# A change to a kernel

A Trainium2 kernel in raw Bass. Each change is traced through the code before it is run; then its result is given, and at the end why.

## The inputs

From the reference program:

~~~python
D_MODEL = 1024
BATCH = 1
SEQ = 256
DEPTH = 2
DEC_BATCH = 8
DEC_SEQ = 1
PAST_LEN = 2048
PAGE_SIZE = 128
N_RET_LAYERS = (DEPTH + 1) // 2
N_HG_LAYERS = DEPTH // 2
RET_HEADS = 4
RET_DK = D_MODEL // RET_HEADS
RET_DV = 2 * D_MODEL // RET_HEADS
RET_QK = RET_HEADS * RET_DK
RET_V = RET_HEADS * RET_DV
HG_EXPAND = 128
HG_HEADS = D_MODEL // HG_EXPAND
HG_DK = HG_EXPAND
HG_DV = D_MODEL // HG_HEADS
HG_W = HG_HEADS * HG_DK
D_FF = 2816
N_EXPERTS = 8
TOP_K = 2
D_FF_EXPERT = 3584
CHUNK = 64
ROPE_THETA = 10000.0
NORM_EPS = 1e-6
GN_EPS = 1e-5
kernel_name = "retnet_hgrn2_hybrid_moe_step"
F32 = jnp.float32
_drawn_inputs = setup_inputs
def setup_inputs(seed: int = 0) -> dict:
    key = jax.random.key(seed)
    ks = jax.random.split(key, 24)
    nrm = lambda k, shape, s: jax.random.normal(k, shape, F32) * s
    d = D_MODEL
    return {
        "x_prompt": nrm(ks[0], (BATCH, SEQ, d), 1.0),
        "x_sample": nrm(ks[1], (DEC_BATCH, DEC_SEQ, d), 1.0),
        "state_retention": nrm(ks[2], (N_RET_LAYERS, DEC_BATCH, RET_HEADS, RET_DK, RET_DV), 0.1),
        "state_hgrn": nrm(ks[3], (N_HG_LAYERS, DEC_BATCH, HG_HEADS, HG_DK, HG_DV), 0.5),
        "norm_mix_g": 1.0 + nrm(ks[4], (DEPTH, d), 0.02),
        "norm_ffn_g": 1.0 + nrm(ks[5], (DEPTH, d), 0.02),
        "final_norm_g": 1.0 + nrm(ks[6], (d,), 0.02),
        "ret_w_in": nrm(ks[7], (N_RET_LAYERS, d, 2 * RET_QK + 2 * RET_V), d ** -0.5),
        "ret_gn_g": 1.0 + nrm(ks[8], (N_RET_LAYERS, RET_V), 0.02),
        "ret_w_out": nrm(ks[9], (N_RET_LAYERS, RET_V, d), RET_V ** -0.5),
        "hg_w_in": nrm(ks[10], (N_HG_LAYERS, d, 4 * HG_W), d ** -0.5),
        "hg_lb_param": 1.0 + nrm(ks[11], (DEPTH, HG_W), 0.1),
        "hg_norm_g": 1.0 + nrm(ks[12], (N_HG_LAYERS, HG_HEADS * HG_DV), 0.02),
        "hg_w_out": nrm(ks[13], (N_HG_LAYERS, HG_HEADS * HG_DV, d), (HG_HEADS * HG_DV) ** -0.5),
        "ffn_w_gate": nrm(ks[14], (N_RET_LAYERS, d, D_FF), d ** -0.5),
        "ffn_w_up": nrm(ks[15], (N_RET_LAYERS, d, D_FF), d ** -0.5),
        "ffn_w_down": nrm(ks[16], (N_RET_LAYERS, D_FF, d), D_FF ** -0.5),
        "moe_router": nrm(ks[17], (N_HG_LAYERS, d, N_EXPERTS), d ** -0.5),
        "moe_w_gate": nrm(ks[18], (N_HG_LAYERS, N_EXPERTS, d, D_FF_EXPERT), d ** -0.5),
        "moe_w_up": nrm(ks[19], (N_HG_LAYERS, N_EXPERTS, d, D_FF_EXPERT), d ** -0.5),
        "moe_w_down": nrm(ks[20], (N_HG_LAYERS, N_EXPERTS, D_FF_EXPERT, d), D_FF_EXPERT ** -0.5),
    }
def setup_inputs(seed=0):
    import zlib
    import numpy as np
    out = dict(_drawn_inputs(seed))
    spreads = {}
    factors = {}
    for name, (base, spread) in spreads.items():
        noise = np.random.default_rng([zlib.crc32(name.encode()), seed]).standard_normal(out[name].shape)
        drawn = base * np.exp(spread * noise) if base else spread * noise
        out[name] = __import__('jax').numpy.asarray(drawn.astype(out[name].dtype))
    for name, factor in factors.items():
        out[name] = (out[name] * factor).astype(out[name].dtype)
    return out
~~~

## The kernel

This version passes the check below. Parts that the changes do not touch are left out, as marked.

~~~python
from contextlib import ExitStack
import numpy as np
import concourse.bass as bass
from concourse import mybir
ALU = mybir.AluOpType
ACT = mybir.ActivationFunctionType
F32 = mybir.dt.float32
F32R = mybir.dt.float32r
I32 = mybir.dt.int32
U32 = mybir.dt.uint32
AX = mybir.AxisListType
P = 128
D = 1024
KD = D // P
NP_ = 256
NS = 8
NT = NP_ + NS
# ... lines 18 to 32 left out
HI_SLOT = 4
MOE_SLOT = (0, 3, 5, 6, 1, 2, 4, RING)
MRING = len(MOE_SLOT)
FPL = 4
UNITS = 6
TG = C // 32
HALF = FE // 2
GW = HALF // 4
HB = HALF // P
EXPERT = tuple((kind, h, z) for h in range(2) for kind in ("g", "u") for z in range(4)) + \
    tuple(("d", h, z) for h in range(2) for z in range(4))
EP = len(EXPERT)
# ... lines 45 to 51 stand in the diff
    _at += _w
NCONST = _at
FIRST = CONST["cos"][0]
def constants():
    c = np.zeros((P, NCONST), np.float32)
    def put(name, v):
        a, b = CONST[name]
        c[:v.shape[0], a:b] = v.reshape(v.shape[0], -1)
    f = np.float32
    half = RDK // 2
    inv = np.power(f(10000.0), -np.arange(half, dtype=f) / f(half)).astype(f)
    pos = np.concatenate([np.arange(NP_), PAST + np.zeros(NS)]).astype(f)
    ang = (pos[None, :] * inv[:, None]).astype(f)
    put("cos", np.cos(ang))
    put("sin", np.sin(ang))
    lg = np.log1p(-np.exp2(-5.0 - np.arange(RH)))
    s, t = np.arange(P)[:, None], np.arange(P)[None, :]
    scale = RDK ** -0.5
    dm = np.zeros((P, RH, 2, P))
    for h in range(RH):
        dm[:, h, 0] = np.where(t >= s, np.exp(np.maximum(t - s, 0) * lg[h]), 0.0) * scale
        dm[:, h, 1] = np.exp((t + P - s) * lg[h]) * scale
    put("dmask", dm.astype(f))
    do = np.zeros((P, 2, RH))
    for st in range(2):
        for h in range(RH):
            do[:, st, h] = np.exp((NP_ - 1 - st * P - np.arange(P)) * lg[h]) * scale
    put("dout", do.astype(f))
    sel = np.zeros((P, NS), f)
    for b in range(NS):
        for k in range(2):
# ... lines 83 to 89 stand in the diff
    put("col_hg", np.broadcast_to(np.eye(2, 32) / P, (P, 2, 32)).astype(f))
    hs = np.zeros((P, NS), f)
    rs = np.zeros((P, 8, P), f)
    for j in range(8):
        hs[32 * (j % 4) + j // 4, j] = 1
        rs[32 * (j % 4) + j // 4, j] = 1
    put("hsel", hs)
    put("rowsel", rs)
    put("ltri", (s < t).astype(f))
    put("slot", np.broadcast_to(np.arange(1, C + 1), (P, C)).astype(f))
    put("exp8", np.broadcast_to(np.arange(8), (P, 8)).astype(f))
    va = np.ones((P, 3), f)
    va[NS:, 2] = 0
    put("valid", va)
    put("reset", np.broadcast_to((np.arange(NP_) % CHUNK != 0), (P, NP_)).astype(f))
    lv = np.zeros((P, 7, P), f)
# ... lines 106 to 108 left out
    put("lvl", lv)
    put("place", 1 + np.arange(P) % 32)
    put("eps", np.broadcast_to(np.array([NEPS, GEPS]), (P, 2)).astype(f))
    return c
GAMMA = [float(np.float32(1.0 - 2.0 ** (-5 - h))) for h in range(RH)]
# ... lines 114 to 124 left out
    return [h for h in range(RH) if TURN_TILE[h] == t]
HG_STEP = (0, 1, 2, 3, 5, 6, 8, 9, 10, 11)
HG_LEVEL = (None, 8, 7, 0, 1, 2, 3, 4, 5, 6)
HG_TILE = [("hi", i) for i in range(8)] + [("hg", i) for i in range(8)]
HUNITS = 3
def products_after(t):
    return [p for p in range(len(HG_STEP)) if HG_STEP[p] == t]
def fills():
    order = []
    add = order.append
    for j in range(4):
# ... lines 136 to 141 stand in the diff
        nonlocal n
        add(((kind, i), n % 4))
        n += 1
    m = 0
    def ret_tile(kind, i):
        nonlocal m
        add(((kind, i), m % 3))
        m += 1
    def retention_fills(t):
        h, j = min(t // 8, RH), t % 8 if t < 8 * RH else t - 8 * RH
        ret_tile(*(("qk", QK_TILES[h][j]) if h < RH and j < 4 else ("v", 4 * h + j - 4) if h < RH else ("g", j)))
# ... lines 153 to 168 left out
                add((("orow", p // 4), 3))
            for u in (2 * p, 2 * p + 1):
                add((("vb", u), 6 + u % 2))
        for g in turns_after(t):
            add((("sot", g), 5))
    for t in range(8 * RH + 16):
        retention_fills(t)
    for h in range(RH):
        add((("mu", h), (4, 5, 7, 6)[h]))
    add((("var", 0), 4))
    for h in range(RH):
# ... lines 180 to 191 stand in the diff
    for i in range(8):
        tile("hq", i)
    for t in range(16):
        add((HG_TILE[t], t % 2))
        if 1 <= t <= 9:
            add((("itr", t - 1), (t - 1) % 2))
        if t == 10:
            add((("srow", 0), 0))
        if 1 <= t <= 8:
            add((("ib", 0, t - 1), 3))
            add((("ib", 1, t - 1), 2))
# ... lines 203 to 233 left out
def hybrid_step(nc, ins, outs):
    FILL, BANKS = fills()
    with ExitStack() as ctx:
        def sb(name, shape, dt=F32, scope=ctx):
            return scope.enter_context(nc.sbuf_tensor(name, shape, dt))
        def sem(name):
            return ctx.enter_context(nc.semaphore(name))
# ... lines 241 to 244 left out
        with ExitStack() as mixers:
            ring = sb("ring", [P, RING * PIECE], scope=mixers)
            x_mem = sb("xT", [P, KD * NT], scope=mixers)
            arena = sb("arena", [P, 14256], scope=mixers)
            h_mem = sb("hT", [P, KD * NT], scope=mixers)
            std = sb("std", [P, NT], scope=mixers)
            rstd = sb("rstd", [P, NT], scope=mixers)
        with ExitStack() as swiglu:
# ... lines 253 to 255 left out
            sb("xT_in_swiglu", [P, KD * NT], scope=swiglu)
            hid_lo_mem = sb("hidden_low", [P, 16 * NT], F32R, scope=swiglu)
            h_parts = sb("h_parts", [P, 2 * KD * NT], F32R, scope=swiglu)
            hid_hi_mem = sb("hidden_high", [P, FT * NT], F32R, scope=swiglu)
        with ExitStack() as projections:
            sb("ring_in_projections", [P, N_SLOT * PIECE], scope=projections)
            n_lo_mem = sb("normed_low", [P, KD * NT], F32R, scope=projections)
            sb("ring_rest_in_projections", [P, (RING - N_SLOT) * PIECE - KD * NT], scope=projections)
            sb("xT_in_projections", [P, KD * NT], scope=projections)
# ... lines 265 to 268 left out
            n_hi_mem = sb("normed_high", [P, KD * NT], F32R, scope=projections)
# ... lines 270 to 274 left out
        earena = sb("expert_arena", [P, 9776])
        ps = ctx.enter_context(nc.psum_tensor("ps", [P, 8, 512], F32))
        def piece(s):
            return ring[:, s * PIECE:(s + 1) * PIECE]
        def cc(name):
            a, b = CONST[name]
            return cst[:, a:b]
        ident, ones = cc("ident"), cc("ones")
        cos, sin = cc("cos"), cc("sin")
        dmask = cc("dmask").rearrange("p (h t) -> p h t", h=RH)
        dout = cc("dout").rearrange("p (s h) -> p s h", s=2)
        col_gn = cc("col_gn").rearrange("p (h m) -> p h m", h=2)
        col_hg = cc("col_hg").rearrange("p (h m) -> p h m", h=2)
        rowsel = cc("rowsel").rearrange("p (h m) -> p h m", h=8)
        lvl = cc("lvl").bitcast(I32).rearrange("p (l m) -> p l m", l=7)
        eps_n, eps_g = cc("eps")[:, 0:1], cc("eps")[:, 1:2]
        def part(tensor, a, *shape):
            n = int(np.prod(shape))
# ... lines 293 to 298 left out
        xT = part(x_mem, 0, KD, NT)
        hT = part(h_mem, 0, KD, NT)
        scratch = (HI_SLOT + 1) * PIECE
        n_hi = part(n_hi_mem, 0, KD, NT)
        n_lo = part(n_lo_mem, 0, KD, NT)
        o_hi = part(o_hi_mem, 0, 16, NT)
        o_lo = part(o_lo_mem, 0, 16, NT)
        oH_hi = part(o_hi_mem, 0, KD, NT)
        oH_lo = n_hi
        x_in = part(arena, 0, 3, D)
        vrow = part(arena, 3 * D, P)
# ... lines 310 to 322 left out
        spare = N_SLOT * PIECE + KD * NT
# ... lines 324 to 329 left out
        h_hi = part(h_parts, 0, KD, NT)
        h_lo = part(h_parts, KD * NT, KD, NT)
# ... lines 332 to 336 left out
        sq_at = [part(arena, 4224, KD, NT), hT, part(arena, 4224, KD, NT)]
        fw_hi = part(ring_lo[HI_SLOT], 0, FPL, D)
# ... lines 339 to 345 left out
        i_tok = part(arena, 10496, 2, D)
# ... lines 347 to 352 left out
        zeros = part(ring, scratch + 7168, 1, D)
# ... lines 354 to 365 left out
        x_tok = part(earena, 0, 3, D)
        h_tok = part(earena, 3072, 3, D)
# ... lines 368 to 370 left out
        y_out = part(cst, CONST["ones"][0], TG, 512)
# ... lines 372 to 375 left out
        xe = part(xe_mem, 0, KD, C)
        g_group = part(hide_mem, 384, 1, 256)
        hide = [part(hide_mem, h * HB * C, HB, C) for h in range(2)]
        squares_at = [h_tok[:, 0, :], xe_mem[:, 0:D], hide_mem[:, 0:D]]
# ... lines 380 to 408 left out
        oab = part(earena, RB + 184, 2, 3, 8)
        mm_ = part(earena, RB + 232, 3, 8)
        rk = part(earena, RB + 256, 4, 8)
        r1 = part(earena, RB + 288, 2, 3, 8)
        va = part(earena, RB + 336, 2, 3)
        vt = part(earena, RB + 344, 2, 3)
        rowf = part(earena, RB + 352, 2, 3)
        rowi = earena[:, RB + 360:RB + 366].bitcast(U32).rearrange("p (a b) -> p a b", a=2)
        red3 = part(earena, RB + 484, 3)
        fsum = part(earena, RB + 488, 3)
        frs = part(earena, RB + 492, 3)
# ... lines 420 to 425 stand in the diff
        s_rot = sem("rotation_loaded")
        s_c2 = sem("further_constants_loaded")
        pad_zero = sem("q_pad_cleared")
        q_pad_ok = sem("q_pad_ready")
        k_smp_ok = sem("sample_k_ready")
        s_v = sem("vectors_loaded")
        bank_full = [sem(f"bank_full{b}") for b in range(8)]
        bank_free = [sem(f"bank_free{b}") for b in range(8)]
        arrived = [sem(f"piece_arrived{s}") for s in range(DRING)]
        moe_arrived = [sem(f"expert_piece_arrived{s}") for s in range(MRING)]
        lb_in = sem("bound_shifted")
# ... lines 437 to 516 left out
        def bank(name, parts=P):
            return ps[0:parts, FILL[name][0], :]
        def filled(eng, name):
            b, k = FILL[name]
            eng.wait_ge(bank_full[b], k + 1)
        def frees(ins, name):
            ins.then_inc(bank_free[FILL[name][0]], 1)
        def freed(eng, name):
            b, k = FILL[name]
            eng.wait_ge(bank_free[b], k + 1)
# ... lines 527 to 574 left out
        F0 = len(blocks)
# ... lines 576 to 612 left out
        def block_closes(n):
            return blocks[n][7] + blocks[n][8] == DEPTH.get(blocks[n][0][0], KD)
# ... lines 615 to 621 left out
        def moe_source(e, kind, h, z):
            if kind == "d":
                rows = ins["moe_w_down"][0][bass.ds(e, 1), HALF * h:HALF * h + HALF, :]
                return rows.rearrange("e (p j) n -> p e (j n)", p=P)[:, :, PIECE * z:PIECE * z + D * moe_blocks(kind, z)]
            w = moe_g if kind == "g" else moe_u
            return w[:, bass.ds(e, 1), 2 * z:2 * z + 2, HALF * h:HALF * h + HALF]
        def moe_dest(kind, t, z):
            if kind == "d":
                return moe_piece(t)[:, 0:D * moe_blocks(kind, z)].rearrange("p (e n) -> p e n", e=1)
# ... lines 631 to 719 left out
        def _(pool):
# ... lines 721 to 748 left out
            pool.dma_start(y_scr[:, :].rearrange("(t p) d -> p t d", p=P),
                           zeros.to_broadcast([P, nz, D])).then_inc(zero_stored, 16)
# ... lines 751 to 786 left out
        def _(act):
# ... lines 788 to 792 left out
                act.wait_ge(act_step, steps[0])
            act.dma_start(x_in[:, 0:2, :], ins["x_prompt"][0].rearrange("(t p) d -> p t d", p=P)).then_inc(s_x, 16)
            act.dma_start(x_in[0:NS, 2, :], ins["x_sample"].rearrange("b s d -> (b s) d")).then_inc(s_x, 16)
            act.dma_start(cst[:, 0:FIRST], ins["consts"][:, 0:FIRST]).then_inc(s_c, 16)
            for src, r, n in ((ins["norm_mix_g"].rearrange("l (k p) -> (l k) p", p=P), VEC["mix"], 16),
                              (ins["norm_ffn_g"].rearrange("l (k p) -> (l k) p", p=P), VEC["ffn"], 16),
                              (ins["ret_gn_g"].rearrange("l (k p) -> (l k) p", p=P), VEC["gn"], 16),
                              (ins["hg_norm_g"].rearrange("l (k p) -> (l k) p", p=P), VEC["hgn"], 8),
                              (ins["hg_lb_param"].rearrange("l (k p) -> (l k) p", p=P), VEC["lb"], 16)):
                act.dma_start(vrow[r:r + n, :], src).then_inc(s_v, 16)
            def gain_high(n, hi, k):
                A.activation(hi[:, k, :], xT[:, k, :], ACT.Copy, scale=vec[:, GAIN[n] + k:GAIN[n] + k + 1])\
# ... lines 805 to 810 stand in the diff
            def high_part(n):
                if blocks[n][1] == ("rwq", 0) and blocks[n][2] == 0:
                    act.wait_ge(first_arrived, 16)
                else:
                    act.wait_ge(arrived[where[blocks[n][1]]], need[blocks[n][1]])
                if n >= FPL:
                    consumed(act, n - FPL)
                A.copy(block_hi(n), block_raw(n)).then_inc(fw_hi_ok, 1)
            def ahead(name):
                for n in blocks_of(name):
                    if n + FPL < NB:
                        high_part(n + FPL)
            act.wait_ge(s_c, 16)
            for j in (2, 3):
                filled(act, ("xt", j))
                frees(A.copy(xT[:, 4 * (j % 2):4 * (j % 2) + 4, P:2 * P],
                             bank(("xt", j)).rearrange("p (a t) -> p a t", a=4)), ("xt", j))
                for i in (0, 4, 5, 2) if j == 2 else (1, 3):
                    freed(act, ("xt", i))
                if j == 3:
                    high_part(0)
                for k in range(4 * (j % 2), 4 * (j % 2) + 4):
                    gain_high(0, n_hi, k)
            for c in range(4):
                square(0, c)
            for n in range(1, FPL):
# ... lines 837 to 842 stand in the diff
                    i = 4 * h + j - 4
                    ahead(("v", i))
                else:
                    ahead(("g", j))
                    freed(act, ("g", j))
                    A.activation(gT[:, j, :], gT[:, j, :], ACT.Silu).then_inc(g_silu, 1)
                if t == 0:
                    root(0)
                g = h - 1
                if h and j == 1:
                    act.wait_ge(s_c2, 16)
                    filled(act, ("kdt", g))
# ... lines 855 to 860 left out
                if h and j in (2, 3):
                    z = j - 2
                    filled(act, ("o", g, z))
                    frees(A.copy(oT[:, 4 * g + 2 * z:4 * g + 2 * z + 2, 0:NP_],
                                 bank(("o", g, z)).rearrange("p (a t) -> p a t", a=2)), ("o", g, z))
                if h and j == 4:
                    act.wait_ge(s_store, 16 * g) if g else None
                    for z in range(2):
                        filled(act, ("st", g, z))
                        frees(A.copy(s_out[:, 512 * z:512 * z + 512], bank(("st", g, z))), ("st", g, z))
                    freed(act, ("st", g, 1))
                    act.dma_start(ret_pout[g], s_out.rearrange("p (k e) -> p k e", k=2)).then_inc(s_store, 16)
                for p_ in pairs_after(t):
                    hd = p_ // 4
                    if p_ % 4 == 3:
# ... lines 876 to 878 left out
                        frees(A.copy(o_rows, bank(("orow", hd))), ("orow", hd))
# ... lines 880 to 894 left out
                    A.activation(sqg[0], oT[:, 4 * h:4 * h + 4, :], ACT.Square).then_inc(sq_ok, 1)
            filled(act, ("var", 0))
            frees(A.activation(std[:, :], bank(("var", 0))[:, 0:NT], ACT.Sqrt, bias=eps_g), ("var", 0))
            for h in range(RH):
                freed(act, ("rs", h))
                A.copy(o_hi[:, 4 * h:4 * h + 4, :], oT[:, 4 * h:4 * h + 4, :]).then_inc(o_hi_ok, 1)
            for i in range(8):
                ahead(("wo", i))
                freed(act, ("wo", i))
                gain_high(1, h_hi, i)
                if i % 2:
# ... lines 906 to 911 stand in the diff
                if kind == "fg":
                    freed(act, ("fg", i))
                    A.activation(sg[:, i % 2, :], sg[:, i % 2, :], ACT.Silu).then_inc(gs_ok, 1)
                if kind == "fu":
                    act.wait_ge(hid_full, i + 1)
                    A.copy(hid_hi[:, i, :], hid[:, i % 2, :]).then_inc(hid_hi_ok, 1)
                if kind == "fd" and block_closes(n) and i == 2:
                    act.wait_ge(lb_in, 1)
                    A.activation(lbt[:, 1:3, :], lbt[:, 1:3, :], ACT.Exp).then_inc(lb_exp, 1)
                if kind == "fd" and block_closes(n):
                    freed(act, ("fd", i))
                    gain_high(2, n_hi, i)
# ... lines 924 to 929 stand in the diff
                freed(act, ("hf", h))
                A.activation(hf[:, h, :], hf[:, h, :], ACT.Sigmoid).then_inc(f_sig, 1)
            act.wait_ge(f_ok, 8)
            A.activation(hf[:, :, 0:NP_], hf[:, :, 0:NP_], ACT.Ln).then_inc(logf_ok, 1)
            def exponential(p):
                act.wait_ge(lev_sub, p)
                A.activation(lev[p % 2], lev[p % 2], ACT.Exp).then_inc(lev_exp, 1)
            def take(p):
                if p == 1:
                    act.wait_ge(zero_stored, 16)
                    for j in range(4):
                        filled(act, ("kt", j))
                        frees(A.copy(kd_tok[:, 4 * j:4 * j + 4, :],
                                     bank(("kt", j)).rearrange("p (a t) -> p a t", a=4)), ("kt", j))
                if p == 2:
                    for j in range(2):
                        filled(act, ("cr", j))
                        frees(A.copy(cross[:, 4 * j:4 * j + 4, :],
                                     bank(("cr", j)).rearrange("p (a t) -> p a t", a=4)), ("cr", j))
                if p >= 7:
# ... lines 950 to 952 left out
                    for j in range(4):
                        filled(act, ("lv", l, j))
                        for z in range(0, P, 2 * m):
                            i = A.copy(att[z:z + m, 2 * j:2 * j + 2, :, z + m:z + 2 * m].rearrange("p h a t -> p (h a) t"),
# ... lines 957 to 965 left out
            for t in range(16):
# ... lines 967 to 969 left out
                if 1 <= t <= 9:
                    filled(act, ("itr", t - 1))
                    o = bank(("itr", t - 1))
                    if t <= 8:
                        d = A.copy(i_tok[:, :, P * t - P:P * t], o[:, 0:256].rearrange("p (a e) -> p a e", a=2))
                    if t >= 2:
                        d = A.copy(s_rows[:, t - 2, :], o[:, 256:384])
                    frees(d, ("itr", t - 1))
                if t == 11:
                    filled(act, ("srow", 0))
                    frees(A.copy(oH[:, :, NP_:NT], bank(("srow", 0))[:, 0:64].rearrange("p (h b) -> p h b", h=8)), ("srow", 0))
# ... lines 981 to 997 left out
                if t == 12:
                    for j in range(4):
                        filled(act, ("ho", j))
                        frees(A.copy(oH[:, 2 * j:2 * j + 2, 0:NP_], bank(("ho", j)).rearrange("p (a t) -> p a t", a=2)),
# ... lines 1002 to 1007 left out
                if t == 13:
                    for j in range(2):
                        filled(act, ("hs", j))
                        frees(A.copy(hs_out[:, 4 * j:4 * j + 4, :], bank(("hs", j)).rearrange("p (a t) -> p a t", a=4)),
# ... lines 1012 to 1018 left out
            for h in range(HH):
                freed(act, ("hrs", h))
                A.copy(oH_hi[:, h, :], oH[:, h, :]).then_inc(o_hi_ok, 1)
# ... lines 1022 to 1028 left out
            def x_rows(q):
                for t in range(3):
                    m = P if t < 2 else NS
                    frees(A.copy(x_tok[0:m, t, 512 * q:512 * q + 512], bank(("tok", t, q), m)), ("tok", t, q))
# ... lines 1033 to 1040 left out
            for t in range(3):
                m = P if t < 2 else NS
                A.activation(std_tok[0:m, t:t + 1], sq_tok[0:m, 1, t:t + 1], ACT.Sqrt, bias=sq_bias[0:m, t:t + 1],
                             scale=1.0 / D).then_inc(std_tok_ok, 1)
# ... lines 1045 to 1052 left out
            with act.Fori(0, rounds) as r:
                for e in range(NE):
# ... lines 1055 to 1058 left out
                    for q in range(2):
                        A.copy(y_out[64 * q:64 * q + 32], ps[64 * q + 32:64 * q + 64, b:b + TG, :]).then_inc(y_half_ok, 1)
# ... lines 1061 to 1064 left out
                    for h in range(2):
# ... lines 1066 to 1068 left out
                        A.activation(act_g, ps[:, b:b + TG, 0:GW], ACT.Silu).then_inc(gate_ok, 1)
            A.activation(red3[:, 0:1], eps_n, ACT.Sqrt)
            act.wait_ge(w_used, rounds * (NE * EP) + 1)
            for t in range(TG):
                A.copy(y_hi[:, t, :], ps[:, moe_bank(NE - 1, 4) + t, :]).then_inc(last_hi_ok, 1)
            for t in range(3):
# ... lines 1075 to 1078 left out
                A.activation(fsum[0:m, t:t + 1], fsum[0:m, t:t + 1], ACT.Sqrt, bias=eps_n[0:m], scale=1.0 / D)\
# ... lines 1080 to 1088 left out
        def _(dve):
# ... lines 1090 to 1126 left out
            def row_scale(n):
                freed(dve, ("ms", n))
                link(V.reciprocal(rstd[:, :], std[:, :]))
# ... lines 1130 to 1139 left out
            for c in range(2):
                for i in ((0, 2, 4, 5), (1, 3))[c]:
                    freed(dve, ("xt", i))
                for k in range(4 * c, 4 * c + 4):
                    gain_low(0, n_hi, n_lo, k)
# ... lines 1145 to 1270 left out
            V.reciprocal(rstd[:, :], std[:, :]).then_inc(r8_ok, 1)
# ... lines 1272 to 1281 left out
            for i in range(9):
# ... lines 1283 to 1286 left out
                if i:
                    freed(dve, ("wo", i - 1))
                    gain_low(1, h_hi, h_lo, i - 1)
# ... lines 1290 to 1292 left out
            for n in range(F0, F1):
                kind, i = blocks[n][0]
                if n == F0:
# ... lines 1296 to 1307 left out
                if n != F0:
# ... lines 1309 to 1313 left out
                if kind == "fd" and block_closes(n):
                    freed(dve, ("fd", i))
                    gain_low(2, n_hi, n_lo, i)
# ... lines 1317 to 1336 left out
            def sums():
                dve.wait_ge(logf_ok, 1)
                for h in range(HH):
                    i = V.tensor_tensor_scan(bcum[:, h, :], cc("reset"), hf[:, h, 0:NP_], 0.0, ALU.mult, ALU.add)
# ... lines 1341 to 1389 left out
            def choose(l):
                if l:
                    freed(dve, ("lv", l - 1, 3))
                for j in range(4):
# ... lines 1394 to 1396 left out
                    if l == 0:
                        i = V.tensor_tensor(dst, src, ident.unsqueeze(1).to_broadcast([P, 4, P]), ALU.mult)
# ... lines 1399 to 1480 left out
            for i in range(8):
# ... lines 1482 to 1484 left out
                if i == 6:
                    dve.wait_ge(sq_tok_ok, 3)
                    V.tensor_scalar(sq_bias[:, 0:2], sq_tok[:, 0, 0:2], 1.0 / D, NEPS, ALU.mult, ALU.add)
                    V.tensor_scalar(sq_bias[0:NS, 2:3], sq_tok[0:NS, 0, 2:3], 1.0 / D, NEPS, ALU.mult, ALU.add)\
# ... lines 1489 to 1503 left out
            experts = cc("exp8").unsqueeze(1).to_broadcast([P, 3, 8])
# ... lines 1505 to 1528 left out
            for t in range(3):
                m = P if t < 2 else NS
                i = V.tensor_scalar(gsel[0:m, t, :], cc("slot")[0:m], reff[0:m, t:t + 1], rstd_tok[0:m, t:t + 1],
# ... lines 1532 to 1555 left out
            def turn_rows(rows):
                V.transpose(xe.rearrange("p k (t s) -> p t k s", t=TG), rows.rearrange("p t (f b) -> p t b f", b=KD))\
# ... lines 1558 to 1575 left out
            with dve.Fori(0, rounds) as r:
                for e in range(NE):
                    i = r * NE + e
                    b = moe_bank(e - 1, 4)
                    for q in range(2):
                        z = slice(64 * q, 64 * q + 32)
                        dve.wait_ge(y_half_ok, i * 2 + (q + 1))
                        V.tensor_tensor(y_out[z], ps[z, b:b + TG, :], y_out[z], ALU.add).then_inc(y_ok, 1)
                    for h in range(2):
# ... lines 1585 to 1587 left out
                        V.tensor_tensor(act_g, act_g, ps[:, b:b + TG, 0:GW], ALU.mult).then_inc(mult_ok, 1)
# ... lines 1589 to 1593 left out
                    if e == 0:
                        dve.wait_ge(last_pos_full, r + 1)
                        for t in range(TG):
                            V.tensor_scalar(last_sel[:, t, :], ps[:, POS_BANK, 0:NT], 32.0 * t, cc("place"),
# ... lines 1598 to 1604 left out
            def late(t):
                m = P if t < 2 else NS
                dve.wait_ge(last_full, t + 1)
                V.scalar_tensor_tensor(out=yf[0:m, t, :].rearrange("p (a n) -> p a n", a=2),
                                       in0=ps[0:m, last_bank[t]:last_bank[t] + 2, :], scalar=w_slot[0:m, t:t + 1],
# ... lines 1610 to 1619 left out
            for t in range(TG):
                dve.wait_ge(last_hi_ok, t + 1)
                V.tensor_tensor(y_lo[:, t, :], ps[:, moe_bank(NE - 1, 4) + t, :], y_hi[:, t, :].bitcast(F32), ALU.subtract)\
# ... lines 1623 to 1628 left out
        def _(pe):
            def claim(name):
                b, k = FILL[name]
                if k:
                    pe.wait_ge(bank_free[b], k)
            def close(ins, name):
                ins.then_inc(bank_full[FILL[name][0]], 1)
            def keep_busy(last, *columns):
                freed(pe, last)
                for n in columns:
                    mm(bank(last)[:, 0:n], ident, cst[:, 0:n])
            def mm(out, lhsT, rhs, first=True, last=True):
                return nc.tensor.matmul(out, lhsT, rhs, start=first, stop=last)
            pe.wait_ge(s_c, 16)
            pe.wait_ge(s_x, 32)
            def turn_x(j):
                claim(("xt", j))
                for a in range(4):
                    k = 4 * (j % 2) + a
                    i = nc.tensor.transpose(bank(("xt", j))[:, P * a:P * a + P], x_in[:, j // 2, P * k:P * k + P], ident)
                close(i, ("xt", j))
            turn_x(0)
            turn_x(2)
            for k in range(KD):
                i = nc.tensor.transpose(bank(("xt", 4))[:, NS * k:NS * k + NS], x_in[0:NS, 2, P * k:P * k + P],
                                        ident[0:NS, 0:NS])
            close(i, ("xt", 4))
            pe.wait_ge(s_v, 80)
# ... lines 1657 to 1670 stand in the diff
                    claim(name)
                pe.wait_ge(fw_hi_ok, n + 1)
                for k in range(k0, k1):
                    kk = base + k
                    if ready:
# ... lines 1676 to 1681 stand in the diff
                if block_closes(n):
                    close(i, name)
                else:
                    i.then_inc(fw_used, 1)
            def normed(n_norm):
# ... lines 1687 to 1693 stand in the diff
                o = bank(dst)
                for a in range(2):
                    i = nc.tensor.transpose(o[:, P * a:P * a + P], kind[:, P * a:P * a + P], ident)
                if samples:
                    i = nc.tensor.transpose(o[0:NS, 256:384], kind[:, NP_:NT], ident)
                close(i, dst)
            def scores(h):
                pe.wait_ge(qk_ready, 2 * (h + 1))
                claim(("sc", h))
                s = bank(("sc", h))
                for k in range(2):
                    mm(s[:, 0:256], kT[:, 2 * h + k, 0:P], qT[:, 2 * h + k, 0:256], k == 0, k == 1)
                for k in range(2):
                    i = mm(s[:, 256:384], kT[:, 2 * h + k, P:256], qT[:, 2 * h + k, P:256], k == 0, k == 1)
                close(i, ("sc", h))
            def k_rows(h):
                claim(("kdt", h))
                for st in range(2):
                    for k in range(2):
                        i = nc.tensor.transpose(bank(("kdt", h))[:, 256 * st + P * k:256 * st + P * k + P],
                                                kT[:, 2 * h + k, P * st:P * st + P], ident)
                close(i, ("kdt", h))
            def attend(h, j):
# ... lines 1717 to 1720 left out
                claim(("o", h, j))
                for e in range(2):
                    a = 512 * h + 256 * j + P * e
                    o = bank(("o", h, j))[:, 256 * e:256 * e + 256]
                    mm(o, v_tok[:, 0, a:a + P], prob[:, 0:256], True, False)
                    i = mm(o[:, P:256], v_tok[:, 1, a:a + P], prob[:, 256:384], False, True)
                close(i, ("o", h, j))
            def states(h):
                freed(pe, ("kdt", h))
                for j in range(2):
                    claim(("st", h, j))
                    for st in range(2):
                        i = mm(bank(("st", h, j)), kdec[:, st, P * j:P * j + P], v_tok[:, st, 512 * h:512 * h + 512],
                               st == 0, st == 1)
                    close(i, ("st", h, j))
            def sample_kq(h):
                pe.wait_ge(k_smp_ok, h + 1)
                pe.wait_ge(s_c2, 16)
                claim(("kq", h))
                for k in range(2):
                    i = mm(bank(("kq", h))[:, 0:NS], ones, kq_smp[:, k, :], k == 0, k == 1)
                close(i, ("kq", h))
            def sample_pair(p_):
                h, r = p_ // 4, p_ % 4
                if r == 0:
                    pe.wait_ge(q_pad_ok, h + 1)
                    claim(("orow", h))
                for c in range(2):
                    u = 2 * p_ + c
                    pe.wait_ge(unit_s[u % UNITS], 16 * (u // UNITS + 1))
                    for k in range(2):
                        a, z = 128 * (2 * k + c) + 31 * r, 32 * (2 * c + k)
                        q = q_pad[:, h % 2, :, :].rearrange("p a b -> p (a b)")[:, a:a + 32]
                        i = mm(ps[z:z + 32, FILL[("orow", h)][0], :], q, unit[:, u % UNITS, 512 * k:512 * k + 512],
                               r == 0, r == 3)
                if r == 3:
                    close(i, ("orow", h))
# ... lines 1758 to 1760 left out
                for c in range(2):
                    u = 2 * p_ + c
                    claim(("vb", u))
                    for e in range(4):
                        col = v_smp[:, 4 * h + e, 2 * r + c:2 * r + c + 1].to_broadcast([P, P])
                        i = nc.tensor.transpose(bank(("vb", u))[:, P * e:P * e + P], col, ident)
                    close(i, ("vb", u))
            def sample_turn(h):
                freed(pe, ("orow", h))
                claim(("sot", h))
                for e in range(4):
                    o = bank(("sot", h))[:, NS * e:NS * e + NS]
                    i = mm(o, o_rows[:, P * e:P * e + P], cc("osel"))
                close(i, ("sot", h))
            for t in range(8 * RH + 16):
                h, j = min(t // 8, RH), t % 8 if t < 8 * RH else t - 8 * RH
                if h < RH and j < 4:
                    project(("qk", QK_TILES[h][j]), 0 if t == 0 else None)
                    if t == 0:
                        mean_square(0)
# ... lines 1781 to 1805 left out
            for h in range(RH):
                freed(pe, ("o", h, 0))
                freed(pe, ("o", h, 1))
                claim(("mu", h))
                for e in range(4):
                    i = mm(bank(("mu", h))[:, 0:NT], cc("mean_gn"), oT[:, 4 * h + e, :], e == 0, e == 3)
                close(i, ("mu", h))
            claim(("var", 0))
            for h in range(RH):
                pe.wait_ge(sq_ok, h + 1)
                for e in range(4):
                    i = mm(ps[32 * h:32 * h + 32, FILL[("var", 0)][0], 0:NT], col_gn[:, 0, :], square_of(h, e), e == 0, e == 3)
                if h < 2:
                    i.then_inc(sq_summed, 1)
            close(i, ("var", 0))
            keep_busy(("orow", 3), 512, 512)
            pe.wait_ge(r8_ok, 1)
            for h in range(RH):
                claim(("rs", h))
                close(mm(bank(("rs", h))[:, 0:NT], rowsel[:, h, :], rstd[:, :]), ("rs", h))
            keep_busy(("orow", 3), 384)
            for i in range(8):
                for n in blocks_of(("wo", i)):
                    product(n, o_hi, o_lo, (lambda k: pe.wait_ge(o_ok, k // 4 + 1)) if i == 0 else None)
            for n in range(F0, F1):
                kind, i = blocks[n][0]
                if kind == "fd":
                    product(n, hid_hi, hid_lo, (lambda k: pe.wait_ge(hid_ok, k + 1)) if i == 0 else None)
# ... lines 1834 to 1842 stand in the diff
                    if a + i == 0:
                        mean_square(2)
            def rows_of_i(t):
                h = t - 1
                if t <= 8:
                    freed(pe, ("hi", h))
                claim(("itr", h))
                o = bank(("itr", h))
                if t <= 8:
                    for a in range(2):
                        i = nc.tensor.transpose(o[:, P * a:P * a + P], itmp[:, h % 2, P * a:P * a + P], ident)
                if h:
# ... lines 1855 to 1857 left out
                    for b in range(NS):
                        c, a = b % 4, 32 * b - b // 4
                        i = mm(ps[32 * c:32 * c + 32, FILL[("itr", h)][0], 256:384], q[:, a:a + 32],
                               hunit[(h - 1) % HUNITS][:, b, :], b < 4, b >= 4)
                close(i, ("itr", h))
            def sample_rows():
                freed(pe, ("itr", 8))
                claim(("srow", 0))
                for h in range(HH):
                    i = mm(bank(("srow", 0))[:, NS * h:NS * h + NS], s_rows[:, h, :], cc("hsel"))
                close(i, ("srow", 0))
            def spread_i(h):
                for z in range(2):
                    claim(("ib", z, h))
                    for a in range(4):
                        col = itmp[:, h % 2, NP_ + 4 * z + a:NP_ + 4 * z + a + 1].to_broadcast([P, P])
                        i = nc.tensor.transpose(bank(("ib", z, h))[:, P * a:P * a + P], col, ident)
                    close(i, ("ib", z, h))
            def attention_product(p):
# ... lines 1877 to 1882 left out
                if p == 1:
                    L = lev[1].rearrange("p (n t) -> p n t", t=P)
                    for j in range(4):
                        claim(("kt", j))
                        for a in range(4):
                            i = nc.tensor.transpose(bank(("kt", j))[:, P * a:P * a + P], L[:, 4 * j + a, :], ident)
                        close(i, ("kt", j))
                elif p == 2:
                    for j in range(2):
                        claim(("cr", j))
                        for a in range(4):
                            h = 4 * j + a
                            i = mm(bank(("cr", j))[:, P * a:P * a + P], L[:, h, 0:P], L[:, h, P:256])
                        close(i, ("cr", j))
                else:
                    for j in range(4):
                        name = ("lv", max(p - 2, 0), j)
                        claim(name)
                        for a in range(4):
# ... lines 1902 to 1906 left out
                            i = mm(bank(name)[:, P * a:P * a + P], x, y)
                        close(i, name)
            def state_product():
                for j in range(4):
                    freed(pe, ("kt", j))
                for j in range(2):
                    claim(("hs", j))
                    for a in range(4):
                        h = 4 * j + a
                        for st in range(2):
                            i = mm(bank(("hs", j))[:, P * a:P * a + P], kd_tok[:, 2 * h + st, :],
                                   i_tok[:, st, P * h:P * h + P], st == 0, st == 1)
                    close(i, ("hs", j))
            def head_outputs():
# ... lines 1921 to 1926 left out
                for j in range(4):
                    claim(("ho", j))
                    for a in range(2):
# ... lines 1930 to 1932 left out
                        mm(o[:, 0:P], i0, att[:, h, 0, :])
                        mm(o[:, P:256], i0, cross[:, h, :], True, False)
                        i = mm(o[:, P:256], i1, att[:, h, 1, :], False, True)
                    close(i, ("ho", j))
            def head_squares():
                claim(("hvar", 0))
                for h in range(HH):
                    pe.wait_ge(sq_ok, RH + 1 + h // 4)
                    c = h % 4
                    i = mm(ps[32 * c:32 * c + 32, FILL[("hvar", 0)][0], 0:NT], col_hg[:, h // 4, :], osq[:, h, :], h < 4, h >= 4)
                close(i, ("hvar", 0))
# ... lines 1944 to 1959 left out
            for h in range(HH):
                claim(("hrs", h))
                close(mm(bank(("hrs", h))[:, 0:NT], rowsel[:, h, :], rstd8), ("hrs", h))
            def finished(k):
                freed(pe, ("hw", k))
                if not k:
                    pe.wait_ge(rt_ok, 1)
                    claim(("lg", 0))
                i = mm(bank(("lg", 0), 32)[:, 0:NT], w_pad[:, k, :], xT[:, k, :], k == 0, k == 7)
                if k == 7:
                    close(i, ("lg", 0))
                for t in range(3):
                    m = P if t < 2 else NS
                    name = ("tok", t, k // 4)
                    if k % 4 == 0:
                        claim(name)
                    i = nc.tensor.transpose(bank(name)[0:m, P * (k % 4):P * (k % 4) + P], xT[:, k, P * t:P * t + m], ident)
                    if k % 4 == 3:
                        close(i, name)
            for i in range(8):
                for n in blocks_of(("hw", i)):
                    product(n, oH_hi, oH_lo, (lambda k: pe.wait_ge(o_ok, RH + k + 1)) if i == 0 else None)
# ... lines 1982 to 1985 left out
            claim(("lgt", 0))
            for t in range(3):
                m = P if t < 2 else NS
                i = nc.tensor.transpose(bank(("lgt", 0), m)[:, 8 * t:8 * t + 8], lg_row[:, P * t:P * t + m], ident[0:8, 0:8])
            close(i, ("lgt", 0))
            keep_busy(("hw", 5), 512, 512)
            pe.wait_ge(mask_ok, 1)
            claim(("rk", 0))
            for t in range(4):
                for s in range(min(t + 1, 3)):
                    m = P if s < 2 else NS
                    i = mm(bank(("rk", 0))[:, 8 * t:8 * t + 8], (cc("ltri") if s == t else ones)[0:m, :], mm_[0:m, s, :],
                           s == 0, s == min(t, 2))
            close(i, ("rk", 0))
# ... lines 2000 to 2006 left out
            for t in range(TG):
                q = t // 2
                if t % 2 == 0:
                    claim(("first", q))
                for s in range(3):
                    m = P if s < 2 else NS
                    for c in range(4):
                        j = mm(bank(("first", q))[32 * c:32 * c + 32, 256 * (t % 2):256 * (t % 2) + 256],
                               gsel[0:m, s, 32 * t:32 * t + 32], x_tok[0:m, s, 256 * c:256 * c + 256], s == 0, s == 2)
                if t in (1, 2):
                    close(j, ("first", q))
# ... lines 2018 to 2022 left out
            with pe.Fori(0, rounds) as r:
                for e in range(NE):
                    n = r * NE + e
                    def rows_times(t, kind, h, z):
                        b = moe_bank(e, 2 * h + (kind == "u"))
                        for k in range(2 * z, 2 * z + 2):
                            w = moe_piece(t)[:, HALF * (k % 2):HALF * (k % 2) + HALF]
                            for g in range(TG):
                                for c in range(4):
                                    i = mm(ps[32 * c:32 * c + 32, b + g, 0:GW], xe[:, k, 32 * g:32 * g + 32],
                                           w[:, GW * c:GW * c + GW], k == 0, k == KD - 1)
                        return i
                    def hidden_times(t, h, z):
                        b = moe_bank(e, 4)
                        for k in range(4 * z, 4 * z + moe_blocks("d", z), 2):
                            for g in range(TG):
                                for c in range(4):
                                    a = k + c % 2
                                    w = moe_piece(t)[:, D * (a % 4) + 512 * (c // 2):D * (a % 4) + 512 * (c // 2) + 512]
                                    i = mm(ps[32 * c:32 * c + 32, b + g, :], hide[h][:, a, 32 * g:32 * g + 32], w,
                                           h == 0 and k == 0, h == 1 and k == HB - 2)
                        return i
                    for t, (kind, h, z) in enumerate(EXPERT):
# ... lines 2046 to 2061 left out
                        if e == 0 and t == 2 * GROUP_PIECES - 1:
                            pe.wait_ge(last_pos_ok, 1)
                            pe.wait_ge(last_sel_ok, r * TG + 1)
                            for s in range(3):
                                m = P if s < 2 else NS
                                i = mm(ps[:, POS_BANK, P * s:P * s + m], pos_wide[0:m, s, :], ident[0:m, 0:m])
                            i.then_inc(last_pos_full, 1)
            pe.wait_ge(mult_ok, last * 2 + 3)
            mm(ps[0:32, last_bank[2], 0:1], ident[:, 0:32], ident[:, 0:1])
            pe.wait_ge(last_sel_ok, rounds * TG + 1)
            mm(ps[0:32, last_bank[2], 0:1], ident[:, 0:32], ident[:, 0:1])
            for s, y in ((0, y_hi), (1, y_hi), (0, y_lo), (1, y_lo), (2, y_hi), (2, y_lo)):
                m = P if s < 2 else NS
                for t in range(TG):
                    pe.wait_ge(last_hi_ok if y is y_hi else last_lo_ok, t + 1)
                    for q in range(2):
                        z = slice(64 * q, 64 * q + 64)
                        i = mm(ps[0:m, last_bank[s] + q, :], last_sel[z, t, P * s:P * s + m], y[z, t, :],
                               y is y_hi and t == 0, y is y_lo and t == TG - 1)
                if y is y_lo:
# ... lines 2082 to 2085 left out
OUTPUTS = [("y_p", (1, NP_, D)), ("y_s", (NS, 1, D)), ("ret_p", (1, 1, RH, RDK, RDV)),
           ("ret_s", (1, NS, RH, RDK, RDV)), ("hg_p", (1, 1, HH, P, P)), ("hg_s", (1, NS, HH, P, P))]
def kernel(**inputs):
# ... lines 2089 to 2091 left out
    arrays = {name: np.ascontiguousarray(inputs[name]) for name in INPUTS}
    arrays["consts"] = constants()
    ins = {n: nc.dram_tensor("in_" + n, a.shape, mybir.dt.from_np(a.dtype), kind="ExternalInput").ap()
# ... lines 2095 to 2099 left out
~~~

## The check

Each version is built for the chip and then run in the instruction-level simulator with its race detector on. The run must end, and the outputs must be finite and agree with the reference within bounds. A version can fail by a data race, a semaphore race, a deadlock, NaN or inf, wrong values, a read of memory that it has not written, or a refusal by the build. The simulator fills memory that was never written with NaN and refuses most reads of bytes that still belong to an earlier tile. The race detector takes semaphore waits and drains, with what follows from them, as order. Queue order serves between TensorE's matmuls and transposes, except in the row-tile case below; on another engine it does not order a compute instruction's write after an earlier compute instruction's read, whatever the distance. It also counts as data races, when nothing orders them, two engines on one PSUM bank and 32-partition quadrant, reads included; two matmuls from different row tiles of one tiling mode into one bank and quadrant; and two Pool instructions in which different Q7 cores both read or both write the same 16 partitions, the cores being counted from each operand's start partition. A wait on an engine's compute instruction covers its earlier compute instructions. Most reads of SBUF or PSUM bytes last written under another tensor's name are refused, padding included.

## Change 1, to the kernel above

~~~diff
--- before.py
+++ after.py
@@ -45,7 +45,7 @@
 GROUP_PIECES = 4
 CONST = {}
 _at = 0
-for _n, _w in (("ident", P), ("mean_d", P), ("eps", 2),
+for _n, _w in (("ident", P), ("all_ones", P), ("col_d", 32), ("eps", 2),
                ("cos", NT), ("sin", NT), ("dmask", RH * 256), ("dout", 2 * RH), ("osel", NS), ("mean_gn", P), ("ones", P), ("col_gn", 64), ("col_hg", 64), ("hsel", NS), ("rowsel", 8 * P),
                ("ltri", P), ("slot", C), ("exp8", 8), ("valid", 3), ("reset", NP_), ("lvl", 7 * P), ("place", 1)):
     CONST[_n] = (_at, _at + _w)
@@ -83,7 +83,8 @@
             sel[32 * (2 * (b % 2) + k) + b // 2, b] = 1
     put("osel", sel)
     put("ident", np.eye(P, dtype=f))
-    put("mean_d", np.full((P, P), 1.0 / D, f))
+    put("all_ones", np.ones((P, P), f))
+    put("col_d", np.broadcast_to(np.eye(1, 32) / D, (P, 1, 32)).astype(f))
     put("mean_gn", np.full((P, P), 1.0 / RDV, f))
     put("ones", np.ones((P, P), f))
     put("col_gn", np.broadcast_to(np.eye(2, 32) / RDV, (P, 2, 32)).astype(f))
@@ -136,6 +137,7 @@
         add((("xt", j), 4 + j))
     add((("xt", 4), 0))
     add((("xt", 5), 1))
+    add((("mp", 0), 7))
     add((("ms", 0), 7))
     n = 0
     def tile(kind, i):
@@ -180,12 +182,14 @@
         add((("rs", h), (5, 6, 7, 4)[h]))
     for i in range(8):
         tile("wo", i)
+    add((("mp", 1), 7))
     add((("ms", 1), 7))
     for i in range(FT):
         tile("fg", i)
         tile("fu", i)
     for i in range(8):
         tile("fd", i)
+    add((("mp", 2), 7))
     add((("ms", 2), 7))
     for i in range(8):
         tile("hf", i)
@@ -420,6 +424,7 @@
         ya = part(ring, MOE_SLOT[0] * PIECE, 3, D)
         yb = part(ring, MOE_SLOT[1] * PIECE, 3, D)
         yf = x_tok
+        part_ms = std[:, :]
         y_scr = nc.dram_tensor("y_scr", (YROWS, D), F32)
         s_x = sem("tokens_loaded")
         s_c = sem("constants_loaded")
@@ -805,6 +810,9 @@
                     .then_inc(h_hi_ok, 1)
             def square(n, c):
                 A.activation(sq_at[n][:, 2 * c:2 * c + 2, :], xT[:, 2 * c:2 * c + 2, :], ACT.Square).then_inc(squares, 1)
+            def sum_parts(n):
+                filled(act, ("mp", n))
+                frees(A.copy(part_ms, bank(("mp", n))[:, 0:NT]), ("mp", n))
             def root(n):
                 filled(act, ("ms", n))
                 frees(A.activation(std[:, :], bank(("ms", n))[:, 0:NT], ACT.Sqrt, bias=eps_n), ("ms", n))
@@ -837,6 +845,8 @@
                 high_part(n)
             for t in range(8 * RH + 16):
                 h, j = min(t // 8, RH), t % 8 if t < 8 * RH else t - 8 * RH
+                if t == 0:
+                    sum_parts(0)
                 if h < RH and j < 4:
                     ahead(("qk", QK_TILES[h][j]))
                 elif h < RH:
@@ -906,6 +916,8 @@
                     square(1, i // 2)
             for n in range(F0, F1):
                 kind, i = blocks[n][0]
+                if n == F0:
+                    sum_parts(1)
                 high_part(n + FPL)
                 if n == F0:
                     root(1)
@@ -924,6 +936,8 @@
                     if i % 2:
                         square(2, i // 2)
             for h in range(HH):
+                if h == 0:
+                    sum_parts(2)
                 ahead(("hf", h))
                 if h == 0:
                     root(2)
@@ -1657,14 +1671,19 @@
             close(nc.tensor.transpose(bank(("xt", 5))[:, 0:NVEC], vrow[0:NVEC, :], ident[0:NVEC, 0:NVEC]), ("xt", 5))
             turn_x(1)
             turn_x(3)
-            def mean_square(n):
-                claim(("ms", n))
+            def mean_square_parts(n):
+                claim(("mp", n))
                 for k in range(KD):
                     if k % 2 == 0:
                         pe.wait_ge(squares, 4 * n + k // 2 + 1)
-                    i = mm(bank(("ms", n))[:, 0:NT], cc("mean_d"), sq_at[n][:, k, :], k == 0, k == KD - 1)
-                close(i, ("ms", n))
-            def product(n, x_hi, x_lo, ready=None):
+                    c = k % 4
+                    i = mm(ps[32 * c:32 * c + 32, FILL[("mp", n)][0], 0:NT], cc("col_d"), sq_at[n][:, k, :], k < 4, k >= 4)
+                close(i, ("mp", n))
+            def mean_square(n):
+                freed(pe, ("mp", n))
+                claim(("ms", n))
+                close(mm(bank(("ms", n))[:, 0:NT], cc("all_ones"), part_ms), ("ms", n))
+            def product(n, x_hi, x_lo, ready=None, between=None):
                 name, _, _, _, _, _, k0, k1, base = blocks[n]
                 o = bank(name)[:, 0:NT]
                 if k0 + base == 0:
@@ -1676,6 +1695,8 @@
                         ready(kk)
                     mm(o, block_hi(n)[:, k - k0, :], x_hi[:, kk, :], kk == 0, False)
                     mm(o, block_hi(n)[:, k - k0, :], x_lo(kk) if x_lo is hid_lo else x_lo[:, kk, :], False, False)
+                if between:
+                    between()
                 pe.wait_ge(fw_lo_ok, n + 1)
                 for k in range(k0, k1):
                     i = mm(o, block_lo(n)[:, k - k0, :], x_hi[:, base + k, :], False, block_closes(n) and k == k1 - 1)
@@ -1687,7 +1708,10 @@
                 return lambda k: pe.wait_ge(h_ready, 8 * n_norm + k + 1)
             def project(name, n_norm=None):
                 for n in blocks_of(name):
-                    product(n, n_hi, n_lo, None if n_norm is None else normed(n_norm))
+                    if n_norm is None:
+                        product(n, n_hi, n_lo)
+                    else:
+                        product(n, n_hi, n_lo, normed(n_norm), lambda: mean_square_parts(n_norm))
             def to_tokens(kind, src, dst, samples=True):
                 freed(pe, src)
                 claim(dst)
@@ -1834,9 +1858,11 @@
                 else:
                     if n == F0:
                         keep_busy(("rs", 1), 512, 384)
-                    product(n, h_hi, h_lo, normed(1) if n == F0 else None)
                     if n == F0:
+                        product(n, h_hi, h_lo, normed(1), lambda: mean_square_parts(1))
                         mean_square(1)
+                    else:
+                        product(n, h_hi, h_lo)
             for a, kind in enumerate(("hf", "hq")):
                 for i in range(8):
                     project((kind, i), 2 if a + i == 0 else None)
~~~

### Trace

1. Hunks in diff order.
 - Constants table: `mean_d` (128 columns) becomes `all_ones` (128) plus `col_d` (32). `cst` grows by 32 floats, 128 bytes per partition.
 - `constants()`: values for both names.
 - `fills()`: three new fills `("mp", n)` on bank 7, each just before `("ms", n)`.
 - `part_ms = std[:, :]`: a second use of the `std` buffer.
 - ACT: `sum_parts(n)` copies bank 7 to `std` and increments `bank_free[7]`. It is called at t == 0, at n == F0 and at h == 0.
 - PE: `mean_square_parts` (eight 32-column matmuls into four quadrants), the new `mean_square` (one matmul), and `product(..., between)`.
 - PE callers: `project` and the F0 branch pass the callback.

2. Constants. The names before "cos" are now ident 0:128, all_ones 128:256, col_d 256:288 and eps 288:290, so `FIRST` is 290. The ACT DMA `cst[:, 0:FIRST]` with `s_c` loads them all, and PE executes `pe.wait_ge(s_c, 16)` at its start. `put("col_d", ...)` reshapes (128, 1, 32) to (128, 32), with column 0 equal to 1/1024 and the rest 0. `all_ones` holds ones. `keep_busy` reads `cst[:, 0:512]`; cos now spans 290:554, so the read still ends inside cos, as it did when cos began at 258. `y_out` takes its offset by name and moves with it. The growth is small and the SBUF total cannot be formed from the printed lines.

3. Arithmetic of `mean_square_parts`. For k = 0, c = 0, start is true and stop false, into rows 0 to 31. k = 3 goes to rows 96 to 127 with start. k = 4 returns to rows 0 to 31 with start false and stop true; k = 7 ends rows 96 to 127. Row 32c receives the sum over partitions of squares k = c and k = c + 4, divided by D; the other 31 rows get zeros. `mean_square` multiplies by all ones over 128 partitions, so every output row is the sum of the four partials, which is the mean square over 1024. No further 1/D is applied, and none is needed.

4. Could the start flags of four open groups in one bank clear each other? The Trainium skill's PSUM page states that a starting matmul clears bits for the whole bank only in the quadrants it writes, and that groups in different quadrants of one bank are independent. Each c owns one quadrant. The contraction is always 128 partitions, so the row tile is the same throughout and only the column tile differs; that page allows different column tiles in one bank. The interrupted product group stands in a tile bank of 0 to 3, not in bank 7. This closes.

5. Bank 7 counts for n = 0. `xt` 3 is fill 0 on bank 7, `mp` 0 is fill 1 and `ms` 0 is fill 2.
 - `claim(("mp", 0))` waits for `bank_free[7] >= 1`, which comes from the ACT copy of `xt` 3.
 - `close` raises `bank_full[7]` to 2, and `filled(act, ("mp", 0))` waits for 2.
 - The copy raises `bank_free[7]` to 2. PE `freed` and `claim` of `ms` both ask for 2.
 - `ms` raises full to 3; `root(0)` waits for 3 and frees to 3; `row_scale` on DVE waits for 3.
 For n = 1 and 2 the names are inserted consecutively in the same list, so the same pattern holds after `rs` 2 (bank 7). Every later number comes from `FILL`, so the shift follows automatically. No two engines are in bank 7 at once: PE writes mp, ACT reads, PE writes ms, ACT reads, each behind a wait.

6. Deadlock at n = 0? ACT order: `high_part(0)`, `gain_high` for all eight k, `square(0, 0..3)`, `high_part(1..3)`, then `sum_parts(0)`, `ahead(...)`, which is `high_part(4)` with `consumed(act, 0)`, then `root(0)`. PE order: the high passes of block 0 need `fw_hi_ok >= 1` and `h_ready` up to 8, then the callback needs `squares` up to 4. All the ACT contributions precede `sum_parts(0)`. PE then waits `fw_lo_ok` and closes the block; `mean_square(0)` needs only the ACT copy, which is ahead of `consumed`. Had `sum_parts` come after `root`, a cycle would exist; it does not. DVE's low part of block 0 was already needed before the old `mean_square(0)` could be issued, so it cannot depend on `ms` 0.

7. n = 1. The ACT wo loop issues `gain_high(1, h_hi, i)` and `square(1, i // 2)` for odd i, giving `squares` 8 before `sum_parts(1)`. PE at F0 waits `h_ready` to 16, `squares` 5 to 8, closes mp, then the low pass and `mean_square(1)`. DVE's `gain_low(1, ...)` for i - 1 = 7 is in its ninth trip, before its F0 loop. ACT's next step after the copy is `high_part(F0 + 4)`, which needs block F0 consumed; PE can finish that without ACT. n = 2: `square(2, 3)` is issued in the fd loop before `sum_parts(2)`, and `ahead(("hf", 0))` comes after it. The same order holds.

8. Is the callback issued more than once? `project` passes it for each block of the name. A second block for `("qk", first)` or `("hf", 0)` would claim `mp` again. The block list is in lines left out. A block slot `part(..., FPL, D)` holds 1024 columns, eight k tiles of 128, which is all of KD. The fg branch on ACT waits `freed(act, ("fg", i))` for every n with no `block_closes` test, consistent with one block for a depth-8 name. At F0 the callback is attached to a single n. The printed lines point to one call each, though they do not prove it for qk.

9. The `std` reuse. The ACT copy writes all 128 partitions by 264 columns, from a bank region whose four quadrants were all written over 0:264. PE reads it after `freed(pe, ("mp", n))`. `root(n)` overwrites it only after `filled(act, ("ms", n))`, raised by the matmul that read it. Does DVE still read an older `std`? Before n = 1, `V.reciprocal(rstd, std).then_inc(r8_ok)` reads it; PE waits `r8_ok` long before mp 1, and ACT waits on mp 1. Before n = 2, the reciprocal in `row_scale(1)` precedes later DVE work that PE must wait for through `fw_lo_ok` and `h_ready` before mp 2 closes. Both close.

10. Could another name own the bytes of `std`? After xT the swiglu scope has 16·264 + 16·264 + 22·264 = 14256 floats, exactly the arena's length, so, if the omitted prefix keeps xT aligned as its name suggests, `hid_hi_mem` ends before hT and std. The layout of the projections scope is partly left out, but `root` writes `std` and DVE reads it in the same phases, with no printed write under another name between `sum_parts` and `root`.

11. Operands: fp32 stationary and moving data, 264 columns within a bank, output starts 0, 32, 64 and 96, as the `var` matmuls use with M = 32. ACT may read PSUM and write SBUF fp32. Squares buffers are read earlier than before on PE, each read guarded by `squares`; later overwriters that wait on `ms` still follow mp in PE order. `mean_square_parts` is defined ahead of its callers, and the lambdas bind `n_norm` of the call in progress.

12. Weighing. No fault was found. The riskiest new access is the ACT copy into `std` while `std` also serves as `root`'s output; `filled(act, ("ms", n))` closes it. The remaining doubt is the unseen block list and scope layout. The forecast is a pass.

Verdict before the run: it passes the check (chance of passing: 90 in 100).

### Result

The version passed the check.

## Why change 1 passed

A near version read memory that it had not written, or went out of bounds:

~~~text
RuntimeError: Attempt to read data for sbuf tensor h_parts (id: 21) accessed memory that's potentially conflicting with
  - expert_arena (line 242, 
~~~

From that version to this one:

~~~diff
--- before.py
+++ after.py
@@ -425,5 +425,5 @@
         yb = part(ring, MOE_SLOT[1] * PIECE, 3, D)
         yf = x_tok
-        part_ms = earena[:, 0:NT]
+        part_ms = std[:, :]
         y_scr = nc.dram_tensor("y_scr", (YROWS, D), F32)
         s_x = sem("tokens_loaded")
~~~

The easiest place to break was the storage behind `part_ms`. At the second norm, ACT's `sum_parts(1)` writes it while the normed activations in `h_parts` are live. `gain_high(1, h_hi, i)` and `gain_low(1, h_hi, h_lo, i - 1)` have filled them, and every gate and up `product(n, h_hi, h_lo)` still reads them.

`part_ms = std[:, :]` keeps this right. After xT the swiglu tensors take 4224 + 4224 + 5808 = 14256 floats, the length of `arena`, and `hT` and then `std` follow, so `std` lies outside `h_parts`. This assumes that the left-out swiglu lines keep xT aligned. `std` is also idle then: its next writer, `root(1)`, waits for the `ms` matmul that reads it.

The near version used `earena[:, 0:NT]`. `expert_arena` is allocated after the `mixers`, `swiglu` and `projections` scopes close, so it reuses their bytes. The message shows a read of `h_parts` meeting bytes of `expert_arena`. Likely the pair is the copy in `sum_parts(1)` and a later `product` matmul; the message names no instruction. The deciding rule comes from the check: most reads of bytes last written under another tensor's name are refused. On a chip that overwrite would likely spoil activations; not run.

The trace in hindsight. The forecast was right. Step 10 decided it, asking whether another name owns the bytes of `std`; its sum 4224 + 4224 + 5808 = 14256 recounts correctly. Step 12 called the overlap with `root`'s output the riskiest, whereas the near version broke on the choice of buffer. One detail of step 6 is false, without effect on the verdict: it puts `high_part(0)` before `gain_high` for all eight k, but the code issues `gain_high` for k = 0 to 3 first, in the trip j == 2. Steps 8 and 10 rested partly on left-out lines: the block list and the layout of the swiglu and projections scopes. The simulator pass settles both doubts for that run: no repeated callback caused a failure, and no read met foreign bytes in `std`.

To carry over. When a change gives an intermediate a home inside an existing buffer, check which tensors of overlapping scopes share those bytes, and whether their contents are still to be read at each point where the intermediate is written.
